# A change to a kernel

A Trainium2 kernel in raw Bass. Each change is traced through the code before it is run; then its result is given, and at the end why.

## The inputs

From the reference program:

~~~python
D_MODEL = 1024
BATCH = 1
SEQ = 1024
DEPTH = 1
N_META = 16
HEAD_DIM = 64
ATTN_HEADS = 8
ATTN_WIDTH = ATTN_HEADS * HEAD_DIM
CONV_WIDTH = D_MODEL - ATTN_WIDTH
CONV_GROUPS = CONV_WIDTH // HEAD_DIM
CONV_K = 3
BLOCK_Q = 128
N_EXPERT_GROUPS = 4
EXPERTS_PER_GROUP = 8
N_EXPERTS = N_EXPERT_GROUPS * EXPERTS_PER_GROUP
TOP_K = 2
D_EXPERT = 512
EXPERT_BLOCK = 128
EPS = 1e-6
MASK_VALUE = -1e30
SPLIT_SIZES = (ATTN_WIDTH, ATTN_WIDTH, ATTN_WIDTH, ATTN_HEADS, CONV_WIDTH, CONV_WIDTH, CONV_WIDTH)
PROJ_COLS = sum(SPLIT_SIZES)
SPLIT_POINTS = tuple(int(p) for p in np.cumsum(SPLIT_SIZES)[:-1])
kernel_name = "hymba_fox_shortconv_hiermoe_block"
_drawn_inputs = setup_inputs
def setup_inputs(seed: int = 0) -> dict:
    key = jax.random.key(seed)
    ks = jax.random.split(key, 20)
    def nrm(k, shape, scale):
        return jax.random.normal(k, shape, jnp.float32) * scale
    return {
        "x": nrm(ks[0], (BATCH, SEQ, D_MODEL), 1.0),
        "meta_tokens": nrm(ks[1], (N_META, D_MODEL), 1.0),
        "norm_mix_g": 1.0 + nrm(ks[2], (DEPTH, D_MODEL), 0.02),
        "w_in": nrm(ks[3], (DEPTH, D_MODEL, PROJ_COLS), D_MODEL ** -0.5),
        "b_forget": jax.random.uniform(ks[4], (DEPTH, ATTN_HEADS), jnp.float32, 1.0, 5.0),
        "q_norm_g": 1.0 + nrm(ks[5], (DEPTH, HEAD_DIM), 0.02),
        "k_norm_g": 1.0 + nrm(ks[6], (DEPTH, HEAD_DIM), 0.02),
        "conv_w": nrm(ks[7], (DEPTH, CONV_K, CONV_WIDTH), CONV_K ** -0.5),
        "attn_out_g": 1.0 + nrm(ks[8], (DEPTH, ATTN_WIDTH), 0.02),
        "conv_out_g": 1.0 + nrm(ks[9], (DEPTH, CONV_WIDTH), 0.02),
        "w_out": nrm(ks[10], (DEPTH, D_MODEL, D_MODEL), D_MODEL ** -0.5),
        "norm_ffn_g": 1.0 + nrm(ks[11], (DEPTH, D_MODEL), 0.02),
        "w_router_group": nrm(ks[12], (DEPTH, D_MODEL, N_EXPERT_GROUPS), D_MODEL ** -0.5),
        "b_router_group": nrm(ks[13], (DEPTH, N_EXPERT_GROUPS), 0.01),
        "w_router_expert": nrm(ks[14], (DEPTH, D_MODEL, N_EXPERTS), D_MODEL ** -0.5),
        "b_router_expert": nrm(ks[15], (DEPTH, N_EXPERTS), 0.01),
        "w_gate": nrm(ks[16], (DEPTH, N_EXPERTS, D_MODEL, D_EXPERT), D_MODEL ** -0.5),
        "w_up": nrm(ks[17], (DEPTH, N_EXPERTS, D_MODEL, D_EXPERT), D_MODEL ** -0.5),
        "w_down": nrm(ks[18], (DEPTH, N_EXPERTS, D_EXPERT, D_MODEL), D_EXPERT ** -0.5),
    }
def setup_inputs(seed=0):
    import zlib
    import numpy as np
    out = dict(_drawn_inputs(seed))
    spreads = {}
    factors = {'q_norm_g': 3.452,
     'k_norm_g': 3.147,
     'attn_out_g': 3.227,
     'conv_out_g': 3.105,
     'norm_ffn_g': 2.898,
     'b_router_group': 6.689,
     'b_router_expert': 5.342}
    for name, (base, spread) in spreads.items():
        noise = np.random.default_rng([zlib.crc32(name.encode()), seed]).standard_normal(out[name].shape)
        drawn = base * np.exp(spread * noise) if base else spread * noise
        out[name] = __import__('jax').numpy.asarray(drawn.astype(out[name].dtype))
    for name, factor in factors.items():
        out[name] = (out[name] * factor).astype(out[name].dtype)
    return out
~~~

## The kernel

This version passes the check below. Parts that the changes do not touch are left out, as marked.

~~~python
import concourse.bass as bass
from concourse import mybir
from contextlib import ExitStack
F32 = mybir.dt.float32
BF16 = mybir.dt.bfloat16
I32 = mybir.dt.int32
U32 = mybir.dt.uint32
F32R = mybir.dt.float32r
ALU = mybir.AluOpType
ACT = mybir.ActivationFunctionType
AX = mybir.AxisListType
P = 128
D = 1024
KT = D // P
# ... lines 15 to 21 left out
CW = D - AW
CT = CW // P
# ... lines 24 to 27 left out
NE = 32
# ... lines 29 to 39 left out
WC = 8 + NE
# ... lines 41 to 52 left out
    def __init__(self, nc, at, end):
        self.nc, self.at, self.end = nc, at, end
    def __call__(self, name, shape, dt=F32):
        n = 1
        for s in shape[1:]:
            n *= s
        size = n * (2 if dt == BF16 else 4)
        t = self.nc.alloc_sbuf_tensor_at(name, list(shape), dt, offset=self.at)
        self.at += -(-size // 32) * 32
        assert self.at <= self.end, (name, self.at, self.end)
        return t
def first_step(r):
    return PAIRS * r + PAIRS + 2
PE_EXTRA = {(0, "a"): "N", (0, "d"): "M", (1, "c"): "W0", (1, "d"): "W1", (2, "c"): "U0", (2, "d"): "U1",
# ... lines 67 to 77 stand in the diff
R7, R6 = NT - 1, NT - 2
# ... lines 79 to 87 stand in the diff
XJOBS.insert(XJOBS.index(("N", META_STEP // PAIRS - 1)) + 1, ("MS", NT - 1))
TAIL_FROM = len(XJOBS)
XJOBS += PE_TAIL + [("PLACE", 0)]
XTURN = {job: n for n, job in enumerate(XJOBS)}
def x_bank(job):
    if job == ("G", R6):
        return 2
    n = XTURN[job] - TAIL_FROM - (XTURN[job] > XTURN[("G", R6)])
    return 5 if n > 0 and n % 2 else 7
def x_before(job):
    return max([n + 1 for n in range(XTURN[job]) if x_bank(XJOBS[n]) == x_bank(job)], default=0)
def ring_jobs():
    jobs = [("T", NT)] + [("T", t) for t in range(NT)]
    for c in range(CT):
# ... lines 102 to 134 left out
def build(nc, x, meta, g_mix, w_in, b_forget, gq, gk, conv_w, g_attn, g_conv, w_out, g_ffn,
          w_rg, b_rg, w_re, b_re, w_gate, w_up, w_down, out):
    ctx = ExitStack()
    with ctx:
        def sem(name):
            return ctx.enter_context(nc.semaphore(name))
        top = BASE + 212864
        small = Plan(nc, BASE, BASE + 24000)
        ident = small("ident", [P, P])
        maskf = small("maskf", [P, P])
        tri = small("tri", [P, P])
        tris = small("tris", [P, P])
        ones = small("ones", [P, P])
        blockones = small("blockones", [P, P])
        iota128 = small("iota128", [P, P])
        ones64 = small("ones64", [P, P], F32R)
        selr = small("selr", [H, CT, P], F32R)
# ... lines 152 to 159 stand in the diff
        bf_b = small("bf_b", [P, H])
        gqk_b = small("gqk_b", [P, 2, HD])
        br_b = small("br_b", [P, WC])
        stat = small("stat", [P, 2, H])
        ms = small("ms", [P, 4])
        negmax = small("negmax", [P, 2, 2])
        rowsum = small("rowsum", [P, 2, H])
        iotag = small("iotag", [P, NE])
        lgt = small("lgt", [P, WC])
        top8 = small("top8", [P, 2, 8])
        top8i = small("top8i", [P, 2, 8], U32)
        gsel = small("gsel", [P, 1])
        expid = small("expid", [P, 2, NT])
# ... lines 173 to 195 left out
        A0 = small.at
        p = Plan(nc, A0, top)
# ... lines 198 to 201 left out
        p.at = x_at + 4 * KT * AW
# ... lines 203 to 206 left out
        raw_b = Plan(nc, v_at, p.at)("raw_b", [P, KT, 3 * P])
        qT_at = p.at
        qT = p("qT", [P, PAIRS, T])
        ck_low = p("ck_low", [P, H // 2, KEYS])
        kT = p("kT", [P, PAIRS, KEYS])
        ck_high = p("ck_high", [P, H // 2, KEYS])
        p.at = qT_at + 66560
        kn_at = p.at
        c_ = Plan(nc, qT_at, kn_at)
        xin = c_("xin", [P, NT + 1, D])
        hn = c_("hn", [P, 2, D])
        sqj = c_("sqj", [P, D])
        part_end = c_.at
# ... lines 220 to 226 stand in the diff
        rsb = c_("rsb", [P, T])
        c_ = Plan(nc, qT_at, part_end)
        conv_parts = [[c_(f"w_{n}_{s}", [P, KT, 3 * P], F32R) for n in ("high", "low")] for s in range(2)]
        k_size, k_hole = 4 * KT * AW // 2, 4 * KT * 3 * P
        wk_low_0 = [Plan(nc, at, kn_at)(f"wk_low_0_{n}", [P, KT // 2, AW // 2], F32R)
                    for n, at in enumerate((qT_at + k_size, qT_at + 28672))]
        wk_high_0 = Plan(nc, qT_at + 20480, kn_at)("wk_high_0", [P, KT, AW // 2], F32R)
        k_parts = [[wk_high_0, wk_low_0],
                   [Plan(nc, qT_at + k_hole * m, kn_at)(f"wk_{n}_1", [P, KT, AW // 2], F32R)
                    for m, n in enumerate(("high", "low"))]]
        c_ = Plan(nc, conv_at, v_at)
        v_parts = [c_(f"wv_{n}", [P, KT, VC], F32R) for n in ("high", "low")]
        c_ = Plan(nc, x_at, conv_at)
# ... lines 240 to 254 left out
        u2sq = y_("u2sq", [P, D])
        raw_at = m_.at
        raw_c = m_("raw_c", [P, KT, VC])
        raw_z = Plan(nc, raw_at, top)("raw_z", [P, CT, D // 2])
        conv_h = Plan(nc, x_at, conv_at)("conv_h", [P, CT, T], F32R)
        conv_l = Plan(nc, part_end, kn_at)("conv_l", [P, CT, T], F32R)
        z_parts = [[Plan(nc, qT_at + 4 * KT * 3 * P * (2 * s + m), kn_at)(f"wz_{n}_{s}", [P, CT, D // 2], F32R)
                    for m, n in enumerate(("high", "low"))] for s in range(2)]
        zx = Plan(nc, conv_at, v_at)("zx", [P, NT, D // 2])
        Z0, K0, Q0, VB = CT + 1, CT + 3, CT + 5, CT + 6
        head_chunk = {("K", 0): K0, ("K", 1): K0 + 1, ("Q", 0): Q0, ("Q", 1): VB + 1}
        n_chunks = CT + 8
        chunk_raw = [(raw_a, raw_b)[u % 2] for u in range(CT + 1)] + [raw_z] * 2 + [raw_c] * 5
        chunk_parts = ([conv_parts[u % 2] for u in range(CT + 1)] + [z_parts[1], z_parts[0]] +
                       k_parts + [q_parts, v_parts, q_parts])
        tab = Plan(nc, conv_at - 8 * TABW, conv_at)("tab", [P, 2 * TABW], I32)
        lists_at = conv_at - 8 * TABW - 4 * 64
        o_ = Plan(nc, lists_at, conv_at)
        scol = o_("scol", [1, COLS], I32)
        a_ = Plan(nc, A0, conv_at)
# ... lines 275 to 282 stand in the diff
        probs = a_("probs", [P, 2, 2, KEYS])
        metas = a_("metas", [P, H, META])
        metamin = a_("metamin", [P, H])
        pT_odd = a_("pT_odd", [P, 2 * (NT + 1) * P])
        lgc = a_("lgc", [WC, P])
        row_codes = a_("row_codes", [P, NT])
        first_code = a_("first_code", [P, 2, FIXED])
        first_sum = a_("first_sum", [P, FIXED])
        first_rows = a_("first_rows", [P, FIXED], I32)
        assert a_.at <= lists_at
        ckT = Plan(nc, conv_at, v_at)("ckT", [H, KEYS])
        b_ = Plan(nc, conv_at, v_at)
        pT = [b_("pT_even", [P, 2 * (NT + 1) * P]), pT_odd]
        aT = Plan(nc, b_.at, v_at)("aT", [P, CT, P])
# ... lines 297 to 299 left out
        oc = Plan(nc, conv_at, v_at - 4 * 2 * D)
# ... lines 301 to 323 left out
        wd = w_("wd", [P, 2, FT, D])
# ... lines 325 to 328 left out
        f_ = Plan(nc, A0, lists_at)
# ... lines 330 to 339 left out
        e_ = Plan(nc, v_at - 4 * (2 * 2 * D), v_at)
        yb = e_("yb", [P, 2, D])
        xg = e_("xg", [P, 2, D])
        l_ = Plan(nc, v_at, top)
        h1t = l_("h1t", [P, NT, D])
        y0 = l_("y0", [P, NT, D])
        y1 = l_("y1", [P, NT, D])
        ps = ctx.enter_context(nc.psum_tensor("ps", [P, 8, 512], F32))
        OB = 6
        big = ps[:, :, :].rearrange("p b n -> p (b n)")
        def buf(job, width, rows=P):
# ... lines 351 to 354 left out
        dram_u2 = nc.dram_tensor("u2_rows", [2 * T, D], F32).ap()
        dram_part = nc.dram_tensor("conv_part_rows", [T, D], F32).ap()
        dram_ck = nc.dram_tensor("minus_cum_gates", [H * KEYS], F32).ap()
        dram_h1 = nc.dram_tensor("h1_rows", [T, D], F32).ap()
        ys = nc.dram_tensor("expert_rows", [2 * T, D], F32).ap()
# ... lines 360 to 393 left out
        heads_turned = sem("heads_turned")
        heads_out = sem("heads_out")
        x_made = sem("x_bank_made")
        x_used = sem("x_bank_used")
        ck_turned = sem("minus_cum_turned")
        ck_out = sem("minus_cum_out")
        ck_in = [sem("ck_low_in"), sem("ck_high_in")]
        ck_masked = [sem("ck_low_masked"), sem("ck_high_masked")]
        ck_back = [sem(f"ck_back_{c}") for c in range(PAIRS)]
        scores_made = sem("scores_made")
        first_meta = sem("meta_scores_of_even_heads")
        scores_taken = sem("scores_taken")
        probs_ready = sem("probs_ready")
        pt_made = sem("pt_made")
# ... lines 408 to 418 stand in the diff
        wo_ready = sem("wo_ready")
        wo_in = sem("wo_in")
        wo_first_in = sem("wo_first_in")
        xr_in = sem("xr_in")
        u2rs_ready = sem("u2rs_ready")
        u2_ready = sem("u2_ready")
        rows_out = sem("u2_rows_out")
        h1_out = sem("h1_rows_out")
        route_ready = sem("route_ready")
        gate_ask = sem("gate_ask")
        both_ready = sem("both_ready")
        slot_ready = sem("slot_ready")
        slots_clear = sem("slot_table_clear")
# ... lines 432 to 466 left out
        def wait_x_made(eng, job):
            eng.wait_ge(x_made, XTURN[job] + 1)
        def wait_x_used(eng, job):
            eng.wait_ge(x_used, XTURN[job] + 1)
# ... lines 471 to 514 left out
        def _(sp):
# ... lines 516 to 520 left out
            def load_chunk(u):
# ... lines 522 to 529 left out
                elif u in (Z0, Z0 + 1):
                    sp.dma_start(raw_z[:, :, :], w_out[AW:, :].rearrange("(k p) c -> p k c", p=P)[
                        :, :, D // 2 * (u - Z0):D // 2 * (u - Z0 + 1)]).then_inc(win_in[u], 16)
# ... lines 533 to 565 left out
            for e in range(2):
                sp.dma_start(wg[:, e, :, :], w_gate[e].rearrange("(p k) f -> p k f", p=P)).then_inc(wg_in[e], 16)
                sp.dma_start(wu[:, e, :, :], w_up[e].rearrange("(p k) f -> p k f", p=P)).then_inc(wu_in[e], 16)
                if e:
                    wait_x_made(sp, ("L", NT - 1))
# ... lines 571 to 607 left out
        def _(pool):
# ... lines 609 to 617 left out
            for tile_, value in ((maskf, 0.0), (tri, 1.0), (tris, 1.0),
                                 (ones, 1.0), (sel, 0.0), (one_b, 1.0), (blockones, 0.0),
                                 (lf, 0.0), (fz, 0.0), (wr, 0.0), (br_b, NEG)):
# ... lines 621 to 644 left out
            pool.dma_start(wr[:, :, 0:NG], w_rg.rearrange("(k p) c -> p k c", p=P), **slow).then_inc(params, 16)
            pool.dma_start(wr[:, :, WC - NE:], w_re.rearrange("(k p) c -> p k c", p=P), **slow).then_inc(params, 16)
# ... lines 647 to 655 left out
            pool.dma_start(br_b[:, WC - NE:], b_re.partition_broadcast(P)).then_inc(params, 16)
# ... lines 657 to 660 left out
            def load_zx(part, n):
                ts, cols = slice(NT // 2 * n, NT // 2 * (n + 1)), slice(D // 2 * part, D // 2 * (part + 1))
# ... lines 663 to 666 left out
            for part in range(2):
                for t in range(NT):
                    n = t // (NT // 2)
                    wait_used(pool, ("Z", t, part))
                    pool.dma_start(dram_part[P * t:P * (t + 1), D // 2 * part:D // 2 * (part + 1)],
# ... lines 672 to 700 left out
            for i in range(NT):
                if 0 < i < NT - 1:
                    place(i - 1)
                elif i:
# ... lines 705 to 710 left out
                wait_x_used(pool, ("W1", i))
# ... lines 712 to 718 left out
            place(R6)
# ... lines 720 to 733 left out
            for s in range(2):
# ... lines 735 to 739 left out
                pool.sem_inc(yb_free, 1)
            pool.sem_inc(yb_free, 1)
# ... lines 742 to 759 left out
            def gather(b, s, n_idx):
# ... lines 761 to 763 left out
                pool.sem_inc(pool_pass, 1)
# ... lines 765 to 768 left out
            def scatter(b, s, n_idx):
# ... lines 770 to 772 left out
                pool.sem_inc(pool_pass, 1)
# ... lines 774 to 777 left out
            def free_result(s, n):
                pool.wait_ge(ys_out[s], 16 * n)
                pool.sem_inc(yb_free, 1)
# ... lines 781 to 800 left out
            pool.sem_inc(all_out, 1)
        @block.tensor
        def _(pe):
            mm = nc.tensor.matmul
# ... lines 805 to 818 left out
            def three(o, lhs, rhs, k, last=KT - 1):
                (a_high, a_low), (b_high, b_low) = lhs, rhs
                mm(o, a_high, b_high, start=(k == 0), stop=False)
                mm(o, a_high, b_low, start=False, stop=False)
                return mm(o, a_low, b_high, start=False, stop=(k == last))
# ... lines 824 to 826 left out
            def channels(kind, c):
# ... lines 828 to 831 left out
                for j in range(n_chunk):
                    for k in range(KT):
                        if kind == "C" and j == 0:
                            wait_half(c, k)
                        last = three(ps[:, 3 * side(job) + j, 0:size],
# ... lines 837 to 839 left out
            def conv_mean(c):
# ... lines 841 to 843 left out
                for j in range(2):
                    last = mm(ps[:, 3 * side(job) + j, :], blockones[:, :], ysq[:, 512 * j:512 * (j + 1)],
                              start=True, stop=True)
                done(job, last)
            def tokens(job, u):
# ... lines 849 to 851 left out
                for k in range(KT):
# ... lines 853 to 855 left out
                    last = three(ps[:, 3 * side(job), 0:n], [x_[:, k, a:a + P] for x_ in (uh, ul)],
                                 [weights(u, s, k, n) for s in range(2)], k)
                done(job, last)
            def turn_cum():
# ... lines 860 to 862 left out
                b0 = 3 * side(job)
                for t in range(NT):
                    nc.tensor.transpose(ps[0:H, b0 + t // 4, P * (t % 4):P * (t % 4 + 1)], cum[:, t, :], ident[:, :])
                done(job, nc.tensor.transpose(ps[0:H, b0 + 2, 0:META], cum[0:META, NT, :], ident[0:META, 0:META]))
# ... lines 867 to 877 left out
            def scores(u):
# ... lines 879 to 881 left out
                for b in range(first_key(i), width(i), 512):
                    n = min(width(i) - b, 512)
                    for a in range(2):
                        o = 1024 * a + b - first_key(i)
                        half_rows = slice(HD * a, HD * (a + 1))
                        last = mm(big[:, o:o + n], qT[half_rows, c, P * i:P * (i + 1)],
# ... lines 888 to 901 left out
            def times_v(u, part, parts):
# ... lines 903 to 909 left out
                for j in range(n * part // parts, n * (part + 1) // parts):
                    r, t = (META, NT) if j == 0 else (P, j - 1)
                    for a in range(2):
                        h = 2 * c + a
                        m = a * n + j
                        last = mm(ps[HD * a:HD * (a + 1), OB, P * c:P * (c + 1)], v[0:r, t, HD * h:HD * (h + 1)],
# ... lines 916 to 918 left out
            def extra(kind, i):
                job = (kind, i)
                if x_before(job):
                    pe.wait_ge(x_used, x_before(job))
                b0 = x_bank(job)
                if kind == "N":
                    pe.wait_ge(l2_ready, i + 1)
                    last = nc.tensor.transpose(ps[0:H, b0, 0:P], l2[:, :], ident[:, :])
                elif kind == "M":
                    pe.wait_ge(asql_ready, i + 1)
                    wait_x_used(pe, ("N", i))
                    mm(ps[:, b0, :], ones64[:, :], asqh[:, :], start=True, stop=False)
                    mm(ps[:, b0, :], ones64[:, :], asql[:, :], start=False, stop=False)
                    for c in range(CT):
                        o = ps[:, b0, P * c:P * (c + 1)]
                        mm(o, selr[:, c, :], l2Th[:, :], start=False, stop=False)
                        last = mm(o, selr[:, c, :], l2Tl[:, :], start=False, stop=(c == CT - 1))
                elif kind in ("W0", "W1"):
                    j = int(kind[1])
# ... lines 938 to 944 stand in the diff
                elif kind in ("U0", "U1"):
                    pe.wait_ge(u2_ready, i + 1)
                    for m in range(KT // 2):
                        k = KT // 2 * int(kind[1]) + m
                        last = nc.tensor.transpose(ps[:, b0, P * m:P * (m + 1)], u2[:, P * k:P * (k + 1)],
                                                   ident[:, :])
# ... lines 951 to 958 stand in the diff
                elif kind == "MS":
                    for a in range(2):
                        if a:
                            pe.wait_ge(first_meta, 1)
                        half_rows = slice(HD * a, HD * (a + 1))
                        for c in range(PAIRS):
                            last = mm(ps[:, b0, META * (2 * c + a):META * (2 * c + a + 1)],
                                      qT[half_rows, c, P * i:P * (i + 1)], kT[half_rows, c, 0:META],
                                      start=True, stop=True)
                        if a == 0:
                            last.then_inc(first_meta, 1)
                elif kind == "G":
                    pe.wait_ge(both_ready, i + 1)
                    mm(ps[:, b0, 0:NE], tris[:, :], both[:, i, :], start=True, stop=False)
                    last = mm(ps[:, b0, 0:NE], ones[:, :], prev[:, i, :], start=False, stop=True)
                elif kind == "FIRST":
                    pe.wait_ge(routing_operands, i - R6 + 1)
                    for k in range(2):
                        last = mm(ps[:, b0, 0:FIXED], rank_hot[:, k, :], first_code[:, k, :],
                                  start=(k == 0), stop=(k == 1))
                elif kind == "CNT":
                    last = mm(ps[0:NE, b0, 0:1], prev[:, NT, :], ones[:, 0:1], start=True, stop=True)
                elif kind == "KIND":
                    pe.wait_ge(routing_operands, 3)
                    mm(ps[0:NE, b0, 0:3], tris[0:NE, 0:NE], kinds[:, :], start=True, stop=True)
                    last = mm(ps[0:NE, b0, 3:6], ones[0:NE, 0:NE], kinds[:, :], start=True, stop=True)
                else:
                    pe.wait_ge(routing_operands, 4)
                    for n in range(STEPS):
                        last = mm(ps[0:1, b0, 0:COLS], codes[:, n:n + 1], placehot[:, n, :],
                                  start=(n == 0), stop=(n == STEPS - 1))
                last.then_inc(x_made, 1)
            def stream(bank, n):
                for _ in range(n):
                    mm(ps[:, bank, :], ones64[:, :], ones64[:, :].unsqueeze(1).broadcast_to([P, 4, P]),
# ... lines 994 to 1012 left out
            for part in range(2):
                for t in range(NT):
                    job = ("Z", t, part)
                    start(job)
                    for k in range(CT):
                        if t == 0 and k % (CT // 2) == 0:
                            pe.wait_ge(chunk_low, 2 * (Z0 + part) + k // (CT // 2) + 1)
                        last = three(ps[:, 3 * side(job), :],
# ... lines 1021 to 1026 left out
            mm(ps[:, 3 * side(job), 0:(NT + 1) * H], tri[:, :], lf[:, :, :].rearrange("p t h -> p (t h)"),
               start=True, stop=False)
            done(job, mm(ps[:, 3 * side(job), 0:(NT + 1) * H], ones[:, :],
# ... lines 1030 to 1081 left out
            def product(m, b, nth, s, ks=range(KT)):
                o = ps[:, {"g": (2, 7)[s], "u": 3}[m], :]
                if ks[0] == 0:
                    pe.wait_ge(x_taken, b + 2)
                for k in ks:
                    if k % (KT // 2) == 0:
                        pe.wait_ge(w_low[m], 2 * nth + k // (KT // 2) + 1)
                    mm(o, xh[s][:, k, :], wh[m][:, k, :], start=(k == 0), stop=False)
                    mm(o, xh[s][:, k, :], wl[m][:, s, k, :], start=False, stop=False)
                    last = mm(o, xl[s][:, k, :], wh[m][:, k, :], start=False, stop=(k == KT - 1))
                if ks[-1] == KT - 1:
                    last.then_inc(done_with[m][s], 1)
            def product_half(b, ks):
                if ks[0] == 0:
# ... lines 1096 to 1098 left out
                for k in ks:
                    for n, m in enumerate("gu"):
                        last = mm(ps[HALF * n:HALF * (n + 1), 7, :], xa[:, k, :], raw[m][:, 1, k, :],
# ... lines 1102 to 1110 left out
            def down(b, nth, s):
                pe.wait_ge(h_taken, b + 2)
                pe.wait_ge(y_taken, b + 1)
                for n in range(2):
                    pe.wait_ge(w_low["d"], 2 * nth + n + 1)
                    for k in range(FT // 2 * n, FT // 2 * (n + 1)):
                        for j in range(2):
                            o, r = ps[:, 5 + j, :], 2 * k + j
                            mm(o, hh[:, k, :], wh["d"][:, r, :], start=(k == 0), stop=False)
                            mm(o, hh[:, k, :], wl["d"][:, s, r, :], start=False, stop=False)
                            last = mm(o, hl[:, k, :], wh["d"][:, r, :], start=False, stop=(k == FT - 1))
                last.then_inc(done_with["d"][s], 1)
            def down_half(b):
# ... lines 1124 to 1126 left out
                for k in range(FT):
                    for j in range(2):
                        last = mm(ps[HALF * j:HALF * (j + 1), 5 + j, :], ha[:, k, :], wd[:, 1, k, 512 * j:512 * (j + 1)],
# ... lines 1130 to 1174 left out
        def _(act):
# ... lines 1176 to 1185 left out
            def high_chunk(u):
# ... lines 1187 to 1189 left out
                elif u == 1:
                    wait_used(act, ("T", NT - 1))
                elif u == VB:
                    act.wait_ge(ck_out, 16)
                elif u >= K0:
# ... lines 1195 to 1197 left out
                for n in range(2):
                    A(chunk_half(chunk_parts[u][0], u, n), chunk_half(chunk_raw[u], u, n),
                      ACT.Copy).then_inc(chunk_high, 1)
            def high_u(t):
# ... lines 1202 to 1204 left out
                A(uh[:, :, a:b], buf(job, KT * P).rearrange("p (k n) -> p k n", k=KT)[:, :, 0:r],
                  ACT.Copy).then_inc(uh_ready, 1)
            act.wait_ge(consts, 1)
            for n, t in enumerate(toks):
                r = rows(t)
                act.wait_ge(x_in[n], 16)
                if n >= 2:
                    act.wait_ge(hn_ready, n - 1)
                then(A(sqj[0:r, :], xin[0:r, n, :], ACT.Square, accum_out=ms[0:r, n % 2:n % 2 + 1]))
                inv_root(ms[0:r, n % 2:n % 2 + 1], ms[0:r, n % 2:n % 2 + 1], 1.0 / D).then_inc(rs_ready, 1)
                if n:
                    high_u(toks[n - 1])
            high_u(toks[-1])
            high_chunk(0)
            high_chunk(1)
            act.wait_ge(consts, 2)
# ... lines 1221 to 1227 stand in the diff
                if c:
                    act.wait_ge(conv_done, c)
                count[0] += 1
                A(rsb[:, :], buf(("R", c), T), ACT.Ln, bias=eps_b[:, :]).then_inc(used[side(("R", c))], 1)
                wait_used(act, ("R", c))
                count[0] -= 1
                A(rsb[:, :], rsb[:, :], ACT.Exp, scale=-0.5).then_inc(rsb_ready, 1)
            for c in range(CT):
                job = ("C", c)
                wait_made(act, job)
                if c:
                    wait_used(act, ("H", c - 1))
                b0 = 3 * side(job)
                A(csb[:, :].rearrange("p (j n) -> p j n", j=3), ps[:, b0:b0 + 3, 0:(T + 2) // 3],
                  ACT.Copy).then_inc(used[side(job)], 1)
# ... lines 1243 to 1248 left out
            for n, t in enumerate(toks):
                job, r = ("V", t, 1), rows(t)
                wait_made(act, job)
                b0 = 3 * side(job)
                A(v[0:r, t, VC:], ps[0:r, b0, 0:AW - VC], ACT.Copy)
                A(fz[0:r, t, :], ps[0:r, b0, AW - VC:AW - VC + H], ACT.Copy).then_inc(used[side(job)], 1)
                if n == 1:
                    conv_root(CT - 1)
                if n == 3:
# ... lines 1258 to 1260 left out
                    for c in range(CT):
                        A(conv_h[:, c, :], conv[:, c, :], ACT.Copy).then_inc(conv_h_ready, 1)
# ... lines 1263 to 1267 left out
            def copy_values(t):
                job, r = ("V", t, 0), rows(t)
                wait_made(act, job)
                A(v[0:r, t, 0:VC], ps[0:r, 3 * side(job), 0:VC], ACT.Copy).then_inc(used[side(job)], 1)
            def copy_heads(n):
# ... lines 1273 to 1277 left out
                own = slice(HH // 2 * part, HH // 2 * (part + 1))
                dst = kT[:, own, slice(*u_cols(t))] if kind == "K" else qT[:, own, P * t:P * (t + 1)]
                A(dst, turned_heads(n).rearrange("p (h n) -> p h n", h=HH // 2)[:, :, 0:r],
                  ACT.Copy).then_inc(heads_out, 1)
            for n, job in enumerate(qk):
# ... lines 1283 to 1291 left out
                if n == CT_AT:
# ... lines 1293 to 1297 left out
                    b0 = 3 * side(job)
                    A(ckT[:, META:].rearrange("p (b n) -> p b n", b=2), ps[0:H, b0:b0 + 2, :], ACT.Copy,
                      scale=-1.0).then_inc(ck_turned, 1)
                    A(ckT[:, 0:META], ps[0:H, b0 + 2, 0:META], ACT.Copy, scale=-1.0).then_inc(ck_turned, 1)
                    act.wait_ge(ck_turned, 2)
                    act.sem_inc(used[side(job)], 1)
# ... lines 1304 to 1311 left out
            def evict(u, g):
# ... lines 1313 to 1317 left out
                A(pT[u % 2][:, P * at:P * (at + n)], turn_buf(g, n), ACT.Copy).then_inc(pt_out[0], 1)
# ... lines 1319 to 1324 left out
            def extra(kind, i):
                if kind == "ASQ":
# ... lines 1327 to 1330 left out
                    A(asqh[:, :], asq[:, :], ACT.Copy).then_inc(asqh_ready, 1)
                elif kind == "ARS":
# ... lines 1333 to 1336 left out
                    A(rsa[:, :], ps[:, x_bank(job), :], ACT.Ln).then_inc(x_used, 1)
                    wait_x_used(act, job)
                    A(rsa[:, :], rsa[:, :], ACT.Exp, scale=-0.5).then_inc(rsa_ready, 1)
                elif kind == "AH":
                    act.wait_ge(aT_ready, i + 1)
                    if i:
                        wait_x_made(act, ("W1", i - 1))
                    A(aTh[:, :, :], aT[:, :, :], ACT.Copy).then_inc(aTh_ready, 1)
                elif kind == "URS":
                    wait_x_used(act, ("W1", i))
                    then(A(u2sq[:, :], h1b[:, :], ACT.Square, accum_out=ms[:, 2:3]))
                    inv_root(ms[:, 2:3], ms[:, 2:3], 1.0 / D).then_inc(u2rs_ready, 1)
                elif kind == "GE":
                    act.wait_ge(gate_ask, i + 1)
                    A(gex[:, :], lgt[:, 0:NG], ACT.Exp, bias=ngm[:, 0:1], accum_out=gsum[:, :])
                    A(gratio[:, :], top8[:, 1, 1:2], ACT.Exp, bias=ngm[:, 1:2]).then_inc(gate_exp, 1)
                else:
                    job = (kind, i)
                    wait_x_made(act, job)
# ... lines 1356 to 1363 stand in the diff
            for u in range(UNITS + 2):
                n = len(turns(u - 1)) if 1 <= u <= UNITS else 0
                extras(u, "a")
                if n:
                    evict(u - 1, 0)
                extras(u, "b")
                if u < UNITS:
                    exponentials(u, 0)
                if n > 2:
                    evict(u - 1, 2)
                extras(u, "c")
                if u < UNITS:
                    exponentials(u, 1)
                for g in range(4, n, 2):
                    evict(u - 1, g)
                if 2 <= u < 2 + CT:
                    act.wait_ge(wo_ready, u - 1)
                    A(woh[:, u - 2, :], wo[:, u - 2, :], ACT.Copy).then_inc(woh_ready, 1)
                extras(u, "d")
            def high(m, b, s, after):
# ... lines 1384 to 1387 left out
                for n in range(2):
                    A(flat_half(wh[m][:, :, :], n), flat_half(raw_kf(m, s), n), ACT.Copy).then_inc(w_high[m], 1)
            for kind, i in ACT_TAIL:
                if kind == "GH":
# ... lines 1392 to 1395 left out
            extra("GE", NT - 1)
            nc.scalar.sem_inc(done_with["d"][1], 1)
            nc.scalar.sem_inc(hid_turned, 1)
            nc.scalar.sem_inc(x_taken, 1)
            nc.scalar.sem_inc(h_taken, 1)
            def high_x(b, s):
                act.wait_ge(x_turned, b + 1)
                A(xh[s][:, :, :].rearrange("p k n -> p (k n)"), big[:, 0:D], ACT.Copy).then_inc(xh_ready, 1)
            def take_x(b):
                act.wait_ge(x_turned, b + 1)
                A(xa[:, :, :].rearrange("p k (a c) -> p (k a) c", a=DEAL),
                  big[:, 0:D].rearrange("p (k a c) -> p (k a) c", k=KT, a=DEAL)[:, :, 0:HALF // DEAL],
                  ACT.Copy).then_inc(x_taken, 1)
# ... lines 1409 to 1416 left out
            def high_hidden(b):
                act.wait_ge(hid_turned, b + 2)
                A(hh[:, :, :].rearrange("p k n -> p (k n)"), ps[:, 4, :], ACT.Copy).then_inc(hh_ready, 1)
            def take_hidden(b):
                act.wait_ge(hid_turned, b + 2)
                A(ha[:, :, :], ps[:, 4, :].rearrange("p (k n) -> p k n", k=FT)[:, :, HALF:],
                  ACT.Copy).then_inc(h_taken, 1)
            def take_y(n_done, n_free, s):
                act.wait_ge(done_with["d"][s], n_done + counted["d"][s])
                act.wait_ge(yb_free, n_free)
                A(yb[:, s, :], big[:, 5 * 512:7 * 512], ACT.Copy).then_inc(y_taken, 1)
            def take_y_half(b):
                act.wait_ge(done_with["d"][1], b // 2 + 1 + counted["d"][1])
                act.wait_ge(yb_free, b + 2)
                then(A(yb[0:HALF, 1, 0:512], ps[0:HALF, 5, :], ACT.Copy))
                A(yb[0:HALF, 1, 512:], ps[HALF:, 6, :], ACT.Copy).then_inc(y_taken, 1)
# ... lines 1433 to 1480 left out
        def _(dve):
# ... lines 1482 to 1489 left out
            def low_chunk(u):
                for n in range(2):
                    dve.wait_ge(chunk_high, 2 * u + n + 1)
                    V.tensor_tensor(chunk_half(chunk_parts[u][1], u, n), chunk_half(chunk_raw[u], u, n),
                                    chunk_half(chunk_parts[u][0], u, n).bitcast(F32),
                                    ALU.subtract).then_inc(chunk_low, 1)
            def low_u(t, n):
# ... lines 1497 to 1499 left out
                V.tensor_tensor(ul[:, :, a:b], buf(job, KT * P).rearrange("p (k n) -> p k n", k=KT)[:, :, 0:r],
                                uh[:, :, a:b].bitcast(F32), ALU.subtract).then_inc(used[side(job)], 1)
            dve.wait_ge(gmix_in, 16)
            for n, t in enumerate(toks):
                r = rows(t)
                dve.wait_ge(rs_ready, n + 1)
                if n >= 2:
                    wait_made(dve, ("T", toks[n - 2]))
                V.scalar_tensor_tensor(hn[0:r, n % 2, :], xin[0:r, n, :], ms[0:r, n % 2:n % 2 + 1],
                                       gmix_b[0:r, :], ALU.mult, ALU.mult).then_inc(hn_ready, 1)
                if n:
                    low_u(toks[n - 1], n - 1)
            low_u(toks[-1], NT)
            low_chunk(0)
# ... lines 1514 to 1521 stand in the diff
                dve.wait_ge(rsb_ready, c + 1)
                V.scalar_tensor_tensor(conv[:, c, :], conv[:, c, :], gconvT[:, c:c + 1], rsb[:, :],
                                       ALU.mult, ALU.mult).then_inc(conv_done, 1)
            for c in range(CT):
                job = ("H", c)
                wait_made(dve, job)
                wait_used(dve, ("C", c))
                b0 = 3 * side(job)
                V.tensor_tensor(uc[:, :].rearrange("p (j n) -> p j n", j=3), ps[:, b0:b0 + 3, 0:(T + 2) // 3],
                                csb[:, :].rearrange("p (j n) -> p j n", j=3), ALU.mult).then_inc(used[side(job)], 1)
                wait_used(dve, job)
                y = conv[:, c, :]
                then(V.tensor_scalar(y, uc[:, 0:T], convwT[:, 0, c:c + 1], None, ALU.mult))
# ... lines 1535 to 1543 left out
            for c in range(CT):
                dve.wait_ge(conv_h_ready, c + 1)
                V.tensor_tensor(conv_l[:, c, :], conv[:, c, :], conv_h[:, c, :].bitcast(F32),
                                ALU.subtract).then_inc(conv_l_ready, 1)
# ... lines 1548 to 1554 left out
            for r, a, b in ((P, 0, NT), (META, NT, NT + 1)):
                ins = V.scalar_tensor_tensor(lf[0:r, a:b, :], fz[0:r, a:b, :], 0.0, fe[0:r, a:b, :],
                                             ALU.min, ALU.subtract)
# ... lines 1558 to 1579 left out
            for n, job in enumerate(qk):
# ... lines 1581 to 1598 left out
                else:
                    dve.sem_inc(kn_ready, 1)
                if n in next_chunk:
                    low_chunk(next_chunk[n])
            def extra(kind, i):
# ... lines 1604 to 1609 left out
                elif kind == "O":
# ... lines 1611 to 1614 left out
                elif kind == "N":
                    job = ("N", i)
                    wait_x_made(dve, job)
                    then(V.tensor_copy(l2Th[:, :], ps[0:H, x_bank(job), 0:P]))
                    V.tensor_tensor(l2Tl[:, :], ps[0:H, x_bank(job), 0:P], l2Th[:, :].bitcast(F32),
                                    ALU.subtract).then_inc(x_used, 1)
                    dve.wait_ge(asqh_ready, i + 1)
                    V.tensor_tensor(asql[:, :], asq[:, :], asqh[:, :].bitcast(F32),
                                    ALU.subtract).then_inc(asql_ready, 1)
                elif kind == "A":
                    dve.wait_ge(rsa_ready, i + 1)
                    if i:
                        wait_x_made(dve, ("W1", i - 1))
                    V.tensor_tensor(aT[:, :, :].rearrange("p k n -> p (k n)"), ot[:, :], rsa[:, :],
                                    ALU.mult).then_inc(aT_ready, 1)
                elif kind == "AL":
                    dve.wait_ge(aTh_ready, i + 1)
                    V.tensor_tensor(aTl[:, :, :], aT[:, :, :], aTh[:, :, :].bitcast(F32),
                                    ALU.subtract).then_inc(aTl_ready, 1)
                elif kind in ("W0", "W1"):
                    job = (kind, i)
                    wait_x_made(dve, job)
                    dve.wait_ge(xr_in, 16 * (i + 1))
                    own = h1b[:, 512 * int(kind[1]):512 * (int(kind[1]) + 1)]
                    V.tensor_tensor(own, ps[:, x_bank(job), :], own, ALU.add).then_inc(x_used, 1)
                elif kind == "U2":
                    dve.wait_ge(u2rs_ready, i + 1)
                    if i:
                        dve.wait_ge(rows_out, 32 * i)
# ... lines 1644 to 1657 stand in the diff
                    if i:
                        wait_x_made(dve, ("LT", i - 1))
                    V.tensor_copy(lgc[:, :], ps[0:WC, x_bank(job), 0:P]).then_inc(x_used, 1)
                elif kind == "LT":
                    job = ("LT", i)
                    wait_x_made(dve, job)
                    if i:
                        dve.wait_ge(gate_exp, i)
                    V.tensor_tensor(lgt[:, :], ps[:, x_bank(job), 0:WC], br_b[:, :], ALU.add).then_inc(x_used, 1)
                elif kind == "RT":
                    wait_x_used(dve, ("LT", i))
                    then(V.max(top8[:, 0, :], lgt[:, 0:8]))
                    then(V.max_index(top8i[:, 0, :], top8[:, 0, :], lgt[:, 0:8]))
                    then(V.tensor_copy(gsel[:, :], top8i[:, 0, 0:1]))
                    then(V.tensor_scalar(rk2[:, 0, :], iotag[:, :], gsel[:, :], NEG, ALU.not_equal, ALU.mult))
                    then(V.tensor_tensor(rk2[:, 1, :], lgt[:, WC - NE:], rk2[:, 0, :], ALU.add))
# ... lines 1674 to 1681 left out
                elif kind == "MS":
                    job = ("MS", i)
                    wait_x_made(dve, job)
                    for n in range(2):
                        hs = slice(H // 2 * n, H // 2 * (n + 1))
                        mine = V.scalar_tensor_tensor(metas[:, hs, :],
                                                      ps[:, x_bank(job), 0:H * META].rearrange(
                                                          "p (h m) -> p h m", h=H)[:, hs, :],
                                                      -1.0, (ck_low, ck_high)[n][:, :, 0:META], ALU.mult, ALU.subtract)
                        if n == 0:
                            then(mine)
                        else:
                            mine.then_inc(x_used, 1)
                    wait_x_used(dve, job)
                    then(V.tensor_reduce(metamin[:, :], metas[:, :, :], AX.X, ALU.min))
                elif kind == "G":
                    job = ("G", i)
                    wait_x_made(dve, job)
                    V.tensor_tensor(rk2[:, :, :], one[:, :, :],
                                    ps[:, x_bank(job), 0:NE].unsqueeze(1).broadcast_to([P, 2, NE]),
                                    ALU.mult).then_inc(x_used, 1)
                    wait_x_used(dve, job)
                    then(V.tensor_reduce(rank[:, :], rk2[:, :, :], AX.X, ALU.add))
                elif kind == "CODE":
# ... lines 1706 to 1708 left out
                elif kind == "HOT":
                    if i == R6:
# ... lines 1711 to 1715 left out
                elif kind == "FIRST":
                    job = ("FIRST", i)
                    if i == R6:
# ... lines 1719 to 1722 left out
                    if i == R6:
                        V.tensor_tensor(first_sum[:, :], ps[:, x_bank(job), 0:FIXED], first_sum[:, :],
                                        ALU.add).then_inc(x_used, 1)
                    else:
                        V.tensor_tensor(idxg[:, :], ps[:, x_bank(job), 0:FIXED], first_sum[:, :],
                                        ALU.add).then_inc(idx_ready, 2)
                        dve.wait_ge(idx_ready, 2)
                        dve.sem_inc(x_used, 1)
                    wait_x_used(dve, job)
                elif kind == "S":
# ... lines 1733 to 1770 left out
            for u in range(UNITS + 2):
# ... lines 1772 to 1787 left out
                if 3 <= u < 3 + CT:
                    dve.wait_ge(woh_ready, u - 2)
                    V.tensor_tensor(wol[:, u - 3, :], wo[:, u - 3, :], woh[:, u - 3, :].bitcast(F32),
                                    ALU.subtract).then_inc(wol_ready, 1)
                if 2 <= u < 2 + CT:
# ... lines 1793 to 1795 left out
                    elif k == 1:
# ... lines 1797 to 1800 left out
            def rest(m, s, n):
                return V.tensor_tensor(flat_half(wl[m][:, s, :, :], n), flat_half(raw_kf(m, s), n),
                                       flat_half(wh[m][:, :, :], n).bitcast(F32), ALU.subtract).then_inc(w_low[m], 1)
# ... lines 1804 to 1809 left out
            def low_x(b, nth, s):
                dve.wait_ge(xh_ready, nth + 1)
                V.tensor_tensor(xl[s][:, :, :].rearrange("p k n -> p (k n)"), big[:, 0:D],
                                xh[s][:, :, :].rearrange("p k n -> p (k n)").bitcast(F32),
                                ALU.subtract).then_inc(x_taken, 1)
            dve.wait_ge(codes_ready, 6)
            wait_x_made(dve, ("FIRST", R6))
            extra("CODE", R7)
            then(V.tensor_scalar(free_expert[:, :], expert[:, :], float(FIXED), None, ALU.is_ge))
            extra("G", R7)
            extra("HOT", R7)
            job = ("CNT", 0)
            wait_x_made(dve, job)
            V.tensor_copy(cnt[:, :], ps[0:NE, x_bank(job), 0:1]).then_inc(x_used, 1)
            wait_x_used(dve, job)
            extra("FIRST", R7)
# ... lines 1826 to 1829 left out
            V.tensor_tensor(small_one, free_expert[:, :], big_one, ALU.subtract).then_inc(routing_operands, 1)
            extra("S", R7)
# ... lines 1832 to 1835 left out
            V.tensor_copy(sums[:, :], ps[0:NE, x_bank(job), 0:6]).then_inc(x_used, 1)
# ... lines 1837 to 1841 left out
            then(V.tensor_scalar(plans[:, 5:6], big_sum, in_pairs, 0.0, ALU.subtract, ALU.max))
            then(V.tensor_scalar(plans[:, 6:7], sums[:, 4:5], in_pairs, 0.0, ALU.subtract, ALU.max))
# ... lines 1844 to 1852 left out
            extra("GT", R7)
# ... lines 1854 to 1864 left out
            then(V.tensor_scalar(place_m[:, :], place_m[:, :], in_pairs, float(FIXED), ALU.subtract, ALU.add))
# ... lines 1866 to 1877 left out
            V.tensor_scalar(rowf[:, :], ps[0:1, x_bank(job), 0:COLS], float(TABC), None, ALU.add).then_inc(x_used, 1)
# ... lines 1879 to 1902 left out
            def low_hidden(b, nth):
                dve.wait_ge(hh_ready, nth + 1)
                V.tensor_tensor(hl[:, :, :].rearrange("p k n -> p (k n)"), ps[:, 4, :],
                                hh[:, :, :].rearrange("p k n -> p (k n)").bitcast(F32),
                                ALU.subtract).then_inc(h_taken, 1)
# ... lines 1908 to 1949 left out
def kernel(**inputs):
# ... lines 1951 to 1962 left out
    args.append(nc.dram_tensor("out_0", (T, D), F32, kind="ExternalOutput").ap())
    build(nc, *args)
    r = _run(nc, [arrays], core_ids=[0])
    return r.results[0]["out_0"].reshape(1, T, D)
~~~

## The check

Each version is built for the chip and then run in the instruction-level simulator with its race detector on. The run must end, and the outputs must be finite and agree with the reference within bounds. A version can fail by a data race, a semaphore race, a deadlock, NaN or inf, wrong values, a read of memory that it has not written, or a refusal by the build. The simulator fills memory that was never written with NaN and refuses most reads of bytes that still belong to an earlier tile. The race detector takes semaphore waits and drains, with what follows from them, as order. Queue order serves between TensorE's matmuls and transposes, except in the row-tile case below; on another engine it does not order a compute instruction's write after an earlier compute instruction's read, whatever the distance. It also counts as data races, when nothing orders them, two engines on one PSUM bank and 32-partition quadrant, reads included; two matmuls from different row tiles of one tiling mode into one bank and quadrant; and two Pool instructions in which different Q7 cores both read or both write the same 16 partitions, the cores being counted from each operand's start partition. A wait on an engine's compute instruction covers its earlier compute instructions. Most reads of SBUF or PSUM bytes last written under another tensor's name are refused, padding included.

## Change 1, to the kernel above

~~~diff
--- before.py
+++ after.py
@@ -67,11 +67,10 @@
             (3, "c"): "L", (3, "d"): "LT", (5, "b"): "G"}
 META_STEP = UNITS - PAIRS - 2
 DVE_EXTRA = {(-1, "d"): "SQ", (0, "a"): "O", (0, "b"): "N", (1, "a"): "A", (1, "b"): "AL", (1, "d"): "W0",
-             (2, "a"): "W1", (2, "b"): "U2", (2, "d"): "U0", (3, "a"): "U1", (3, "d"): "L", (4, "a"): "LT",
+             (2, "a"): "W1", (2, "b"): "U2", (3, "a"): "U1", (3, "d"): "L", (4, "a"): "LT",
              (4, "d"): "RT", (5, "c"): "G", (6, "c"): "GT"}
 FOLLOWS = {"G": "S"}
-ACT_EXTRA = {(0, "b"): "ASQ", (1, "a"): "ARS", (1, "b"): "AH", (2, "a"): "URS", (2, "d"): "U0", (3, "a"): "U1",
-             (5, "d"): "GE"}
+ACT_EXTRA = {(0, "b"): "ASQ", (1, "a"): "ARS", (1, "b"): "AH", (2, "a"): "URS", (2, "d"): "U0", (5, "d"): "GE"}
 def extras_at(table, step, place):
     return [(kind, r) for r in reversed(range(NT)) for (rel, at), kind in table.items()
             if at == place and step == first_step(r) + rel and step < UNITS + 2]
@@ -79,9 +78,9 @@
 PE_TAIL = [("N", R7), ("M", R7), ("W0", R7), ("G", R6), ("W1", R7), ("FIRST", R6), ("U0", R7), ("U1", R7), ("L", R7),
            ("LT", R7), ("G", R7), ("CNT", 0), ("FIRST", R7), ("KIND", 0)]
 DVE_TAIL = [("O", R7), ("LT", R6), ("N", R7), ("A", R7), ("AL", R7), ("RT", R6), ("GL", 0), ("GL", 1), ("W0", R7),
-            ("G", R6), ("W1", R7), ("HOT", R6), ("U2", R7), ("FIRST", R6), ("S", R6), ("GT", R6), ("U0", R7), ("U1", R7),
+            ("G", R6), ("W1", R7), ("HOT", R6), ("U2", R7), ("FIRST", R6), ("S", R6), ("GT", R6), ("U1", R7),
             ("L", R7), ("LT", R7), ("RT", R7)]
-ACT_TAIL = [("ASQ", R7), ("ARS", R7), ("AH", R7), ("GH", 0), ("GE", R6), ("URS", R7), ("U0", R7), ("U1", R7)]
+ACT_TAIL = [("ASQ", R7), ("ARS", R7), ("AH", R7), ("GH", 0), ("GE", R6), ("URS", R7), ("U0", R7)]
 STREAMED = {("N", R7): 4, ("M", R7): 7, ("W0", R7): 13, ("U0", R7): 12, ("L", R7): 4, ("LT", R7): 2, ("G", R7): 10,
             ("FIRST", R7): 3, ("KIND", 0): 6}
 XJOBS = [job for u in range(UNITS + 2) for place in "abcd" for job in extras_at(PE_EXTRA, u, place)]
@@ -152,8 +151,7 @@
         l2 = small("l2", [P, H])
         l2Th = small("l2Th", [H, P], F32R)
         l2Tl = small("l2Tl", [H, P], F32R)
-        wrh = small("wrh", [P, KT, WC], F32R)
-        wrl = small("wrl", [P, KT, WC], F32R)
+        wr = small("wr", [P, KT, WC])
         gattnT = small("gattnT", [P, CT])
         gconvT = small("gconvT", [P, CT])
         convwT = small("convwT", [P, 3, CT])
@@ -220,7 +218,6 @@
         gmix_b = Plan(nc, c_.at, kn_at)("gmix_b", [P, D])
         csb = c_("csb", [P, T + 2])
         early = Plan(nc, c_.at, kn_at)
-        wr = early("wr", [P, KT, WC])
         sel = early("sel", [H, CT, P])
         uc = c_("uc", [P, T + 2])
         ysq = c_("ysq", [P, T])
@@ -275,8 +272,8 @@
         wo = Plan(nc, A0, conv_at)("wo", [P, CT, D])
         h1b = a_("h1b", [P, D])
         u2 = a_("u2", [P, D])
-        u2Th = a_("u2Th", [P, KT, P], F32R)
-        u2Tl = a_("u2Tl", [P, KT, P], F32R)
+        u2T = a_("u2T", [P, KT, P])
+        a_.at = A0 + 4 * CT * D
         gffn_b = a_("gffn_b", [P, D])
         woh = a_("woh", [P, CT, D], F32R)
         wol = a_("wol", [P, CT, D], F32R)
@@ -408,11 +405,10 @@
         pt_out = [sem("pt_out_even"), sem("pt_out_odd")]
         pv_done = sem("pv_done")
         o_taken = sem("o_taken")
+        u2T_first = sem("first_half_of_u2T")
         asqh_ready = sem("asqh_ready")
         asql_ready = sem("asql_ready")
         exact_ready = sem("exact_ready")
-        wrl_ready = sem("wrl_ready")
-        u2Th_ready = sem("u2Th_ready")
         l2_ready = sem("l2_ready")
         rsa_ready = sem("rsa_ready")
         aT_ready = sem("aT_ready")
@@ -938,7 +934,6 @@
                     pe.wait_ge(aTl_ready, i + 1)
                     if i == 0:
                         pe.wait_ge(wol_ready, CT)
-                        pe.wait_ge(wrl_ready, 1)
                     for k in range(CT):
                         last = three(ps[:, b0, :], [a[:, k, :] for a in (aTh, aTl)],
                                      [w[:, k, 512 * j:512 * (j + 1)] for w in (woh, wol)], k, CT - 1)
@@ -951,8 +946,7 @@
                 elif kind == "L":
                     wait_x_used(pe, ("U1", i))
                     for k in range(KT):
-                        last = three(ps[0:WC, b0, 0:P], [w[:, k, :] for w in (wrh, wrl)],
-                                     [u[:, k, :] for u in (u2Th, u2Tl)], k)
+                        last = mm(ps[0:WC, b0, 0:P], wr[:, k, :], u2T[:, k, :], start=(k == 0), stop=(k == KT - 1))
                 elif kind == "LT":
                     wait_x_used(pe, ("L", i))
                     last = nc.tensor.transpose(ps[:, b0, 0:WC], lgc[:, :], ident[0:WC, 0:WC])
@@ -1221,7 +1215,6 @@
             act.wait_ge(params, 16 * NPAR)
             A(ones64[:, :], blockones[:, :], ACT.Copy).then_inc(exact_ready, 1)
             A(selr[:, :, :], sel[:, :, :], ACT.Copy).then_inc(exact_ready, 1)
-            A(wrh[:, :, :], wr[:, :, :], ACT.Copy).then_inc(exact_ready, 1)
             act.wait_ge(consts, 2)
             def conv_root(c):
                 wait_made(act, ("R", c))
@@ -1356,8 +1349,8 @@
                     if i:
                         wait_x_made(act, ("L", i - 1))
                     ks = slice(KT // 2 * int(kind[1]), KT // 2 * (int(kind[1]) + 1))
-                    A(u2Th[:, ks, :].rearrange("p k n -> p (k n)"), ps[:, x_bank(job), :],
-                      ACT.Copy).then_inc(u2Th_ready, 1)
+                    A(u2T[:, ks, :].rearrange("p k n -> p (k n)"), ps[:, x_bank(job), :],
+                      ACT.Copy).then_inc(u2T_first, 1)
             def extras(u, place):
                 for kind, i in extras_at(ACT_EXTRA, u, place):
                     extra(kind, i)
@@ -1514,8 +1507,7 @@
             low_chunk(1)
             dve.wait_ge(consts, 2)
             dve.wait_ge(params, 16 * NPAR)
-            dve.wait_ge(exact_ready, 3)
-            V.tensor_tensor(wrl[:, :, :], wr[:, :, :], wrh[:, :, :].bitcast(F32), ALU.subtract).then_inc(wrl_ready, 1)
+            dve.wait_ge(exact_ready, 2)
             then(V.tensor_scalar(gqk_b[:, 0, :], gqk_b[:, 0, :], HD ** -0.5, None, ALU.mult))
             then(V.tensor_tensor(gqk_b[:, 0, :], gqk_b[:, 0, :], gqk_b[:, 1, :], ALU.mult))
             def conv_norm(c):
@@ -1644,14 +1636,15 @@
                         wait_x_made(dve, ("U1", i - 1))
                     V.scalar_tensor_tensor(u2[:, :], h1b[:, :], ms[:, 2:3], gffn_b[:, :], ALU.mult,
                                            ALU.mult).then_inc(u2_ready, 1)
-                elif kind in ("U0", "U1"):
+                elif kind == "U1":
                     job = (kind, i)
-                    j = int(kind[1])
-                    dve.wait_ge(u2Th_ready, 2 * i + j + 1)
-                    ks = slice(KT // 2 * j, KT // 2 * (j + 1))
-                    V.tensor_tensor(u2Tl[:, ks, :].rearrange("p k n -> p (k n)"), ps[:, x_bank(job), :],
-                                    u2Th[:, ks, :].rearrange("p k n -> p (k n)").bitcast(F32),
-                                    ALU.subtract).then_inc(x_used, 1)
+                    dve.wait_ge(u2T_first, i + 1)
+                    dve.sem_inc(x_used, 1)
+                    wait_x_made(dve, job)
+                    if i:
+                        wait_x_made(dve, ("L", i - 1))
+                    V.tensor_copy(u2T[:, KT // 2:, :].rearrange("p k n -> p (k n)"),
+                                  ps[:, x_bank(job), :]).then_inc(x_used, 1)
                 elif kind == "L":
                     job = ("L", i)
                     wait_x_made(dve, job)
~~~

### Trace

1. The diff, hunk by hunk.
- Tables: DVE loses `(2, "d"): "U0"`, ACT loses `(3, "a"): "U1"`.
- Tails: the same two entries leave `DVE_TAIL` and `ACT_TAIL`.
- `small`: `wrh`, `wrl` (F32R) become one F32 `wr`.
- `early`: `wr` goes, so `sel` moves to its start.
- `a_`: `u2Th`, `u2Tl` become `u2T`, then `a_.at = A0 + 4 * CT * D`.
- Semaphores: `u2T_first` is added; `wrl_ready` and `u2Th_ready` go.
- PE: W0's wait on `wrl_ready` goes; L becomes one fp32 matmul per k.
- ACT: the copy into `wrh` goes; the U0 copy writes `u2T` and increments `u2T_first`.
- DVE: `exact_ready` is awaited at 2 and the `wrl` subtract goes; U1 increments `x_used` for U0, then copies the second half of `u2T`.

2. Space. `wr` takes 8*40*4 = 1280 bytes where two such buffers stood, so `small` shrinks by 1280 and `A0` falls by 1280, a multiple of 32. In `a_`, `h1b`, `u2` and `u2T` end at A0+12288, and the assignment sets 16384 (4*4*1024), which is where the four old 4096-byte buffers ended. `gffn_b` and all that follows keep their offsets from `A0`. Space closes.

3. `sel` in `early`. It takes 4*128*4 = 2048 bytes per partition at the start of what later becomes `uc` (1026*4 = 4104 bytes). It still lies wholly within `uc`. Can DVE write `uc` before ACT has read `sel`? ACT's second `exact_ready` increment follows the copy into `selr`, and DVE waits for `exact_ready` 2 before the conv work. The third increment went with its copy and the printed wait was lowered with it, so no printed wait is left short. A wait for 3 in omitted lines cannot be ruled out by print, but none is shown.

4. Who writes `wr` before PE reads it? Pool's memset list names `wr`, then two DMAs fill columns 0:4 and 8:40 and increment `params`; columns 4 to 7 keep the memset zero. All of that is under the name `wr`, and the buffer now lives in `small`, which `uc` and later plans starting at `A0` do not reach. PE lost its wait on `wrl_ready`: what orders its read? DVE executes `dve.wait_ge(consts, 2)` and `dve.wait_ge(params, 16 * NPAR)` before any extra. PE's L executes `wait_x_used(pe, ("U1", i))`, which DVE's later copy meets. DMA completion, DVE's wait and DVE's increment form a chain to PE, so the read is ordered.

5. Operands. `wr[:, k, :]` is [128,40] fp32, `u2T[:, k, :]` is [128,128] fp32, and the output is 40 partitions by 128 fp32, inside one bank. The kernel already multiplies fp32 by fp32 with `tris` and `both`. k=0 has start and k=7 has stop. Values: wr times u2T replaces a three-term split of the same product, so the router logits should not lose precision. DVE's new copy goes PSUM to SBUF, both fp32, with 512 elements on each side; it is legal.

6. `u2T` hazards. ACT writes k 0:4 and DVE writes k 4:8, which are disjoint bytes. Row i=0: the bytes A0+8192..12288 belonged to `wo[:, 2, :]`. PE's W0 at i=0 waits `wol_ready` for CT, so DVE's reads of `wo` and, through `woh_ready`, ACT's are finished. W0 made leads to DVE W0, W1, URS, U2, then PE U0 and ACT U0, so both writers come after. Row i=3: ACT waits `("L", 2)` made, and so does DVE, hence PE has read the old contents. Row 7 uses the same waits with 6. Read side: L waits `x_used` past U1; DVE's U1 lies behind `dve.wait_ge(u2T_first, i + 1)`, so both halves are written. Closed.

7. Count of `x_used`. Per row r, PE jobs at steps 4r+8 c and d are U0 and U1. Row r-1's last PE job is rel 5 b = 4r+7 b, and row r+1 starts at 4r+10 a, so no other job falls between. DVE increments W1 at (2,a), then U0 by `sem_inc` and U1 by the copy at (3,a), L at (3,d), LT at (4,a): the XJOBS order, with one increment per job. Can the sequencer's `sem_inc` overtake the increment of W1? `u2T_first` for row i needs PE U0, which needs `u2_ready`, which needs URS, which waited on W1's `x_used`. It cannot.

8. PSUM bank. Before the tail, n is negative and `x_bank` gives 7 for each of these jobs. PE's U1 waits `x_used` of U0, and that now follows ACT's completed read. In the tail, without G R6: W1 is n=3 on bank 5, FIRST R6 n=4 on 7, U0 n=5 on 5, U1 n=6 on 7, L n=7 on 5, LT n=8 on 7. U0 waits for W1's use, U1 for FIRST R6's, L for U1's, which implies U0's. ACT reads U0 in bank 5 while U1 goes to bank 7. No two engines meet in a bank.

9. Deadlock in the tail? DVE order: W1, HOT, U2, FIRST R6, S, GT, U1. At U1 it waits for `u2T_first` 8, from ACT U0, from PE U0, which needs `u2_ready` 8 and W1's use; both come earlier on DVE. ACT's URS before it needs W1 and GE R6 needs RT R6, earlier in `DVE_TAIL`. FIRST R6 ends with `wait_x_used(dve, job)`, so the next `sem_inc` is ordered behind it. U1's `sem_inc` comes before `wait_x_made(dve, job)`, so DVE does not hold what PE needs. Closed.

10. Deadlock in the loop? PE's U1 at place d of step s=4r+8 now waits for DVE's place a of step s+1, where it once waited for place d of step s. If DVE needed `scores(s+1)` before place a, PE could not supply them. The PE and DVE loop bodies are partly left out. An indication: PE's N of row r+1 at (0,a), step 4r+10, waits on bank 7 for LT of row r, which DVE releases at (4,a), the same step and place. So DVE reaches place a of a step needing at most what PE issues before its own place a. Whether PE issues scores between d and the next a is in omitted lines. ACT's printed loop puts `extras(u, "a")` first in the step. ACT's U0 at (2,d) needs only U0 made and L of the earlier row. No cycle is shown by printed lines.

11. Removed ACT U1: its only outputs were `u2Th_ready` and half of `u2Th`, whose printed users are gone. Later overlays such as the second `wg`/`wu` load keep `wait_x_made(sp, ("L", NT - 1))`, which still covers the last read of `u2T`.

12. Weighing. Space, operands, first writes, counts and banks close. The riskiest new access is PE's U1 overwriting bank 7 after ACT alone read U0; `dve.wait_ge(u2T_first, i + 1)` before `dve.sem_inc(x_used, 1)` closes it. The residual risk is the later release of U0 against the omitted loop order, a possible hang. The forecast is a pass.

Verdict before the run: it passes the check (chance of passing: 80 in 100).

### Result

The version passed the check.

## Why change 1 passed

A near version failed with a data race:

~~~text
RaceCondition: Single-core race (core 0)
WRITE(gffn_b_160) without proper synchronization with prior op WRITE(wo_156) that updates wo_in to 48, but this WRITE only waited on wo_in >= 0. Both are SDMA packets (numbered per (queue, engine) ring, over the whole run, in the order their producers registered them): prior is packets on HWDGE queue of SP (qSPDynamicHW) engines 0,1,2,3,4,5,6,7,8,9,10,11,12,13,14,15 (#33 on engine 0); current is packets on HWDGE queue of SP (qSPDynamicHW) engines 0,1,2,3,4,5,6,7,8,9,10,11,12,13,14,15 (#34 on engine 0): same ring (engine 0), but no packet from #33 up to (not including) #34 carries DMB or WB, an [cut]
[cut]
~~~

From that version to this one:

~~~diff
--- before.py
+++ after.py
@@ -274,4 +274,5 @@
         u2 = a_("u2", [P, D])
         u2T = a_("u2T", [P, KT, P])
+        a_.at = A0 + 4 * CT * D
         gffn_b = a_("gffn_b", [P, D])
         woh = a_("woh", [P, CT, D], F32R)
@@ -405,4 +406,5 @@
         pv_done = sem("pv_done")
         o_taken = sem("o_taken")
+        u2T_first = sem("first_half_of_u2T")
         asqh_ready = sem("asqh_ready")
         asql_ready = sem("asql_ready")
@@ -1349,5 +1351,5 @@
                     ks = slice(KT // 2 * int(kind[1]), KT // 2 * (int(kind[1]) + 1))
                     A(u2T[:, ks, :].rearrange("p k n -> p (k n)"), ps[:, x_bank(job), :],
-                      ACT.Copy).then_inc(x_used, 1)
+                      ACT.Copy).then_inc(u2T_first, 1)
             def extras(u, place):
                 for kind, i in extras_at(ACT_EXTRA, u, place):
@@ -1637,6 +1639,7 @@
                 elif kind == "U1":
                     job = (kind, i)
+                    dve.wait_ge(u2T_first, i + 1)
+                    dve.sem_inc(x_used, 1)
                     wait_x_made(dve, job)
-                    wait_x_used(dve, ("U0", i))
                     if i:
                         wait_x_made(dve, ("L", i - 1))
~~~

The easiest place to break was the layout of `a_`. `wo` starts at `A0` and is [128, 4, 1024] fp32, 16384 bytes per partition. With `u2Th` and `u2Tl` replaced by one `u2T`, `h1b`, `u2` and `u2T` end at `A0` + 12288. `a_.at = A0 + 4 * CT * D` moves the next allocation to `A0` + 16384, so `gffn_b` starts where `wo` ends. Before the change, the four buffers of 4096 bytes gave that separation.

The near version lacks this line. Its `gffn_b` lay on the bytes of `wo[:, 3, :]`, and the message names that pair: the write of `gffn_b` against the earlier SP write of `wo`, having "only waited on wo_in >= 0". The rule, from the message and the Trainium skill's DMA page, is that two DMAs on one queue or ring that write the same bytes are not ordered without a completion wait.

`u2T` still overlies `wo[:, 2, :]`, but it is written late: PE's first W0 waits `pe.wait_ge(wol_ready, CT)`, so `wo` has been consumed before U0 is made.

The near version also differed in who increments `x_used` for U0; its message does not reach that. In the passing version `dve.wait_ge(u2T_first, i + 1)` precedes `dve.sem_inc(x_used, 1)`, so PE's U1 follows ACT's read of bank 7.

On a chip. No chip run of this version is shown, and a pass in the simulator leaves that open.

The trace in hindsight. The forecast was right. Step 2 decided it: 12288 against 16384, and `gffn_b` kept clear of `wo`. Step 11 has one false remark: the printed `wait_x_made(sp, ("L", NT - 1))` stands after the second `wg` and `wu` loads, so it does not hold them back and can guard only what SP issues after it, in lines left out. The verdict did not rest on that remark. Step 12 nevertheless named the bank 7 reuse as the riskiest access, while the near version's failure lay in the layout that step 2 had closed. Step 10 left the loop order of PE and DVE open because those lines are left out; the run ended, which settles that doubt for the simulator. Step 3's doubt about an unprinted wait for a third `exact_ready` increment is settled too, since such a wait could not have been met.

To carry over. When a buffer is removed from a plan laid over another tensor's bytes, add up where the next allocation now starts and check that a DMA into it cannot fall on a tensor that an earlier, unawaited DMA fills.
